# A change to a kernel

A Trainium2 kernel in raw Bass. Each change is traced through the code before it is run; then its result is given, and at the end why.

## The inputs

From the reference program:

~~~python
D_MODEL = 1024
BATCH = 1
SEQ = 2048
DEPTH = 1
DEC_BATCH = 8
DEC_SEQ = 8
PAST_LEN = 16384
PAGE_SIZE = 128
N_MEM = 256
MIX_WIDTH = 2 * D_MODEL
ML_WIDTH = D_MODEL
ML_HEADS = 4
ML_HEAD_DIM = ML_WIDTH // ML_HEADS
CONV_CH = D_MODEL // 2
CONV_K = 3
XA_WIDTH = D_MODEL // 2
XA_HEADS = 4
XA_HEAD_DIM = XA_WIDTH // XA_HEADS
CHUNK = 64
EPS = 1e-6
IN_SIZES = [ML_WIDTH] * 5 + [ML_HEADS, ML_HEADS] + [CONV_CH] * 4 + [XA_WIDTH] * 2
IN_COLS = sum(IN_SIZES)
kernel_name = "hybrid_mlstm_shortconv_memxattn_step"
_drawn_inputs = setup_inputs
def setup_inputs(seed: int = 0) -> dict:
    key = jax.random.key(seed)
    ks = jax.random.split(key, 20)
    nrm = jax.random.normal
    f32 = jnp.float32
    x_prompt = nrm(ks[0], (BATCH, SEQ, D_MODEL), f32)
    x_sample = nrm(ks[1], (DEC_BATCH, DEC_SEQ, D_MODEL), f32)
    state_mlstm_C = 0.05 * nrm(ks[2], (DEPTH, DEC_BATCH, ML_HEADS, ML_HEAD_DIM, ML_HEAD_DIM), f32)
    state_mlstm_n = 0.5 * nrm(ks[3], (DEPTH, DEC_BATCH, ML_HEADS, ML_HEAD_DIM), f32)
    state_mlstm_m = jax.random.uniform(ks[4], (DEPTH, DEC_BATCH, ML_HEADS), f32, 0.0, 4.0)
    state_conv = 0.5 * nrm(ks[5], (DEPTH, DEC_BATCH, CONV_K - 1, CONV_CH), f32)
    cache_mem_k = nrm(ks[6], (DEPTH, DEC_BATCH, N_MEM, XA_HEADS, XA_HEAD_DIM), f32)
    cache_mem_v = nrm(ks[7], (DEPTH, DEC_BATCH, N_MEM, XA_HEADS, XA_HEAD_DIM), f32)
    mem_prompt = nrm(ks[8], (BATCH, N_MEM, D_MODEL), f32)
    g_norm = 1.0 + 0.05 * nrm(ks[9], (DEPTH, D_MODEL), f32)
    w_in = nrm(ks[10], (DEPTH, D_MODEL, IN_COLS), f32) * D_MODEL ** -0.5
    forget_bias = jnp.tile(jnp.linspace(3.0, 6.0, ML_HEADS, dtype=f32), (DEPTH, 1))
    b_if = jnp.concatenate([0.1 * nrm(ks[11], (DEPTH, ML_HEADS), f32),
                            forget_bias + 0.1 * nrm(ks[12], (DEPTH, ML_HEADS), f32)], axis=-1)
    g_head = 1.0 + 0.05 * nrm(ks[13], (DEPTH, ML_WIDTH), f32)
    conv_w = nrm(ks[14], (DEPTH, CONV_K, CONV_CH), f32) * CONV_K ** -0.5
    conv_b = 0.02 * nrm(ks[15], (DEPTH, CONV_CH), f32)
    g_mem = 1.0 + 0.05 * nrm(ks[16], (DEPTH, D_MODEL), f32)
    w_mem_kv = nrm(ks[17], (DEPTH, D_MODEL, 2 * XA_WIDTH), f32) * D_MODEL ** -0.5
    w_out = nrm(ks[18], (DEPTH, MIX_WIDTH, D_MODEL), f32) * MIX_WIDTH ** -0.5
    g_final = 1.0 + 0.05 * nrm(ks[19], (D_MODEL,), f32)
    return {"x_prompt": x_prompt, "x_sample": x_sample,
            "state_mlstm_C": state_mlstm_C, "state_mlstm_n": state_mlstm_n,
            "state_mlstm_m": state_mlstm_m, "state_conv": state_conv,
            "cache_mem_k": cache_mem_k, "cache_mem_v": cache_mem_v,
            "mem_prompt": mem_prompt,
            "g_norm": g_norm, "w_in": w_in, "b_if": b_if, "g_head": g_head,
            "conv_w": conv_w, "conv_b": conv_b, "g_mem": g_mem, "w_mem_kv": w_mem_kv,
            "w_out": w_out, "g_final": g_final}
def setup_inputs(seed=0):
    import zlib
    import numpy as np
    out = dict(_drawn_inputs(seed))
    spreads = {}
    factors = {'g_head': 2.912, 'conv_b': 8.0, 'cache_mem_k': 3.737, 'cache_mem_v': 2.917}
    for name, (base, spread) in spreads.items():
        noise = np.random.default_rng([zlib.crc32(name.encode()), seed]).standard_normal(out[name].shape)
        drawn = base * np.exp(spread * noise) if base else spread * noise
        out[name] = __import__('jax').numpy.asarray(drawn.astype(out[name].dtype))
    for name, factor in factors.items():
        out[name] = (out[name] * factor).astype(out[name].dtype)
    return out
~~~

## The kernel

This version passes the check below. Parts that the changes do not touch are left out, as marked.

~~~python
from contextlib import ExitStack
import concourse.bass as bass
from concourse import mybir
F32 = mybir.dt.float32
F32R = mybir.dt.float32r
ALU = mybir.AluOpType
ACT = mybir.ActivationFunctionType
AX = mybir.AxisListType
P = 128
D = 1024
KD = D // P
T = 2048
DB, DT = 8, 8
TS = DB * DT
TT = T + TS
NT = T // P
H = 4
HD = 256
# ... lines 19 to 27 left out
KM = 8
WORK_PARTS = [(0, 1024), (1024, 1536), (1536, 2048)]
class Semaphores:
    def __init__(self, nc):
        self.nc, self.made, self.phase = nc, {}, 0
    def __getitem__(self, name):
        if name not in self.made:
            self.made[name] = self.nc.alloc_semaphore(f"{name}_{self.phase}")
# ... lines 36 to 41 left out
def wait(eng, sem, value):
    if isinstance(value, int) and value <= 0:
        return
    eng.wait_ge(sem, value)
def layer(nc, x_prompt, x_sample, st_C, st_n, st_m, st_conv, mem_k, mem_v, mem_prompt,
# ... lines 47 to 50 left out
    with ctx:
        S = Semaphores(nc)
# ... lines 53 to 55 left out
        def sb(c, name, shape, dt=F32, side="left"):
            return c.enter_context(nc.sbuf_tensor(name, shape, dt, side=side))
        w = dict(
            qk=dram("scr_qk", (16, P, TT)), xa=dram("scr_xa", (8, P, TT)), vo=dram("scr_vo", (16, P, TT)), z=dram("scr_z", (8, P, TT)),
# ... lines 60 to 65 left out
        bank = [ctx.enter_context(nc.psum_tensor(f"bank{i}", [P, 512], F32)) for i in range(8)]
        ident = sb(ctx, "ident", [P, P])
        columns = gate_columns(lambda *a: sb(ctx, *a))
        raw = sb(ctx, "raw", [P, KD, 512])
        work = sb(ctx, "work", [P, 2120])
        with ExitStack() as c:
            xf = sb(c, "xf", [P, 7, 4, HALF])
        with ExitStack() as c:
# ... lines 74 to 79 stand in the diff
            xh = sb(c01, "xh", [P, 7, 4, HALF], F32R)
            xl = sb(c01, "xl", [P, 7, 4, HALF], F32R)
            with ExitStack() as c:
                prep(nc, S, lambda *a: sb(c, *a), bank, ident, w, xf, xh, xl, raw, work, x_prompt, x_sample,
                     g_norm, mem_prompt, g_mem, w_mem_kv, w_in, mk_prompt, mv_prompt)
            with ExitStack() as c:
                project(nc, S, lambda *a: sb(c, *a), bank, ident, w, xf, convw, wstage, xh, xl, raw, work, columns, late, x_prompt, x_sample,
                        g_norm, w_in, w_out, b_if, g_head, conv_w, conv_b, st_conv, st_m, conv_prompt, conv_sample,
                        m_prompt, m_sample)
        S.phase_done()
        area = sb(ctx, "area", [P, AREA])
        nT = sb(ctx, "nT", [P, 2, DB * H])
        mask, smask = sb(ctx, "mask", [P, P]), sb(ctx, "smask", [P, 4 * DT])
        with ExitStack() as c:
# ... lines 94 to 104 stand in the diff
                sg=sb("sg", [P, 3, 2, H]))
def qk_tiles(raw):
    return raw.ap().rearrange("p k n -> p (k n)").rearrange("p (s f t) -> p s f t", s=2, f=16)
def late_weights(raw):
    return raw.ap().rearrange("p (k a) n -> p k (a n)", a=2)
# ... lines 110 to 123 left out
    at = a - PASS * s
# ... lines 125 to 133 left out
def prep(nc, S, sb, bank, ident, w, xf, xh, xl, raw, work, x_prompt, x_sample, g_norm, mem_prompt, g_mem,
# ... lines 135 to 141 left out
    sq = sb("sq", [P, D])
# ... lines 143 to 199 left out
    def _(act):
# ... lines 201 to 223 left out
        for i in range(4):
            act.wait_ge(S["kv_copied"], i + 1)
            st, kv = i // 2, i % 2
# ... lines 227 to 264 left out
    def _(pe):
        pe.wait_ge(S["ident_ready"], 1)
        done = [0]
# ... lines 268 to 314 left out
    at = FIRST_COLUMN[kind] + 2 * P * i
    return [(slice(0, 2 * P), rows[:, :, at:at + 2 * P])]
class Chain:
    def __init__(self, eng, sem, base=0):
        self.eng, self.sem, self.base, self.n = eng, sem, base, 0
# ... lines 320 to 365 left out
def project(nc, S, sb, bank, ident, w, xf, convw, wstage, xh, xl, raw, work, columns, late, x_prompt, x_sample, g_norm, w_in, w_out, b_if,
# ... lines 367 to 426 left out
        s, at = q // UNITS_A_PASS, place(q) - after
# ... lines 428 to 431 left out
        to, at = {"qk": (w["qk"], 2 * i), "v": (w["vo"], 2 * i), "o": (w["vo"], 8 + 2 * i), "z": (w["z"], 2 * i),
                  "qx": (w["xa"], 2 * i), "zx": (w["xa"], 4 + 2 * i), "cv": (w["yc"], i)}[kind]
# ... lines 434 to 445 left out
    def _(sp):
# ... lines 447 to 459 left out
        def store(q):
            if q < 0 or JOBS[q][1] == "gate":
                return
            kind, p = JOBS[q][1], CN.pair[q] % 2
            for n in stored_rows(kind)[::-1]:
                if kind in ("z", "zx"):
                    sp.wait_ge(S["post"], CN.posted[q][0] + 2 - n)
                elif kind == "cv":
                    sp.wait_ge(S["post"], CN.posted[q][0] + 1)
                else:
                    sp.wait_ge(S["out_dve"], 3 * CN.pair[q] + (2 if n else 3))
                    if n:
                        sp.wait_ge(S["out_pool"], CN.pair[q] + 1)
                sp.dma_start(dest(q, n), stage[:, p, n, :]).then_inc(late if q == N - 1 else S[f"stored{p}{n}"], 16)
# ... lines 474 to 576 left out
    def _(pool):
# ... lines 578 to 596 left out
        def add(q):
            if JOBS[q][1] == "gate":
                return
            r = CN.pair[q]
            pool.wait_ge(S["snap"], 4 * r + 4)
            before_write(pool, q, 1)
            pool.tensor_tensor(outputs(q)[1][1], snap[:, 3, :], snap[:, 1, :], ALU.add).then_inc(S["out_pool"], 1)
# ... lines 604 to 620 left out
        def sums(q):
# ... lines 622 to 624 left out
            done = sum(len(pieces(x + 1, i)) for x in range(s + 1) for i in range(6))
# ... lines 626 to 725 left out
    def _(act):
# ... lines 727 to 830 left out
        def squares(q):
# ... lines 832 to 839 left out
            done = turned_before(s, i)
# ... lines 841 to 876 left out
    def _(dve):
# ... lines 878 to 890 left out
        def evacuate(q, i):
# ... lines 892 to 896 left out
            out, src, add, n = {3: (c11, h, 0, 0), 5: (c12, g, 2, 1), 6: (c21, h, 3, 0)}[i]
# ... lines 898 to 992 left out
        def gate_chain(q, i):
# ... lines 994 to 1012 left out
            if (at, i) == (10, 4):
                ch.sync()
                dve.tensor_tensor_scan(gt[:, :], gi[:, :], gz[:, :], -3.0e38, ALU.max, ALU.add).then_inc(S["gate_scanned"], 1)
# ... lines 1016 to 1025 left out
            if (at, i) == (18, 2):
                ch.sync()
                dve.tensor_scalar(gz[:, :], gt[:, :], -1.0, None, ALU.mult).then_inc(S["gate_r"], 1)
                dve.tensor_tensor(gF[:, :], gF[:, :], gt[:, :], ALU.add).then_inc(S["gate_r"], 1)
            if (at, i) == (20, 1):
                dve.wait_ge(S["gate_ws"], 1)
                dve.tensor_scalar(gw[:, :], gw[:, :], K_SCALE, None, ALU.mult).then_inc(S["gate_ws_scaled"], 1)
        def norm(q):
# ... lines 1034 to 1041 left out
            dve.scalar_tensor_tensor(xin[:n, :], xin[:n, :], rs[:n, i:i + 1], gx[:n, :], ALU.mult,
                                     ALU.mult).then_inc(S["x_normed"], 1)
# ... lines 1044 to 1058 left out
        dve.memset(columns["sg"][:, 0:2], 0.0).then_inc(S["gate_set"], 1)
        dve.memset(columns["sg"][:, 2:3], 1.0).then_inc(S["gate_set"], 1)
# ... lines 1061 to 1076 left out
TILES = NT + 1
SAMPLE_JOBS = {7: 0, 11: 1}
AREA = 8200
def tile_slots(area):
    br = [area[:, at:at + 1024].rearrange("p (a h t) -> p a h t", a=2, h=H) for at in (0, 4096)]
    vo = area[:, 1024:3072].rearrange("p (f t) -> p f t", f=16)
    z = area[:, 3072:4096].rearrange("p (f t) -> p f t", f=8)
    v1 = [area[:, at:at + 1028].rearrange("p (h e) -> p h e", h=H) for at in (5120, 6148)]
    return br, vo, z, v1, area[:, 7176:8200]
def load_gates(sp, w, br, t, sem):
    c = slice(t * P, (t + 1) * P)
    sp.dma_start(br[t % 2][:, 0, :, :], w["negr"][:, c].partition_broadcast(P)).then_inc(sem, 16)
# ... lines 1089 to 1095 stand in the diff
    kraw = raw.ap().rearrange("p (b a) d -> p b a d", a=2)
    late_h, late_l = sb("x_wx_h", [P, 4, D], F32R), sb("x_wx_l", [P, 4, D], F32R)
    conv_h, conv_l = convw[:, 0], convw[:, 1]
    wxh, wxl = ([*(c[:, k, :] for k in range(4)), *(a[:, k, :] for k in range(4))]
                for c, a in ((conv_h, late_h), (conv_l, late_l)))
# ... lines 1101 to 1106 stand in the diff
    pr = four(area[:, 0:1024])
    pT = area[:, 1024:2048].rearrange("p (h s t) -> p h s t", h=H, s=2)
    mv = area[:, 2048:3072].rearrange("p (s e) -> p s e", s=2)
    xq = (xq0, four(area[:, 3072:3584]))
    xz = (four(area[:, 3584:4096]), four(area[:, 4096:4608]))
    yc = (yc0, four(area[:, 4608:5120]))
    xst = four(area[:, 5120:5632])
# ... lines 1114 to 1122 stand in the diff
        if t in SAMPLE_JOBS:
            jobs.append(("s", SAMPLE_JOBS[t]))
        jobs.append(("t", t))
    at = {job: n for n, job in enumerate(jobs)}
    s_at = [at["s", 0], at["s", 1]]
    def due(t):
        if t + 1 >= NT:
            return []
        return list(range(at["t", t] + 1, at["t", t + 1] + 1))
    WM_FIRST = 10
# ... lines 1133 to 1136 left out
    def width(t):
        return P if t < NT else TS
# ... lines 1139 to 1141 left out
    def _(sp):
# ... lines 1143 to 1150 left out
        def load_c(t):
            if 0 < t < TILES:
                wait(sp, S["cv_split"], t - 1)
                sp.dma_start(yc[t % 2][:, :, 0:width(t)], w["yc"][:, :, cols(t)].rearrange("f p t -> p f t")).then_inc(S[f"yc_loaded{t % 2}"], 16)
        def load_x(t):
            if t < TILES:
                wait(sp, S[f"acc_stored{t % 2}"], 16 * (t // 2))
                src = tile_rows(x_rows, t) if t < NT else x_smp
# ... lines 1159 to 1165 stand in the diff
        load_c(1)
        load_x(0)
        load_x(1)
        load_z(1)
        load_q(2)
        sp.dma_start(nrow[:, :], st_n[0].rearrange("b h d -> (b h) d")).then_inc(S["s_n_loaded"], 16)
        for t in range(TILES):
# ... lines 1173 to 1178 stand in the diff
            if t >= 1:
                store(t - 1)
                load_x(t + 1)
            if t == WM_FIRST:
                sp.wait_ge(S["s_K_turned"], 2 * DB)
                for a in range(2):
                    sp.dma_start(qk_tiles(raw)[:, a, :, :],
# ... lines 1186 to 1203 stand in the diff
        pool.memset(smask[:, :], 0.0).then_inc(S["mask_zero"], 1)
        pool.wait_ge(S["mask_zero"], 2)
        pool.affine_select(out=mask[:, :], in_=mask[:, :], compare_op=ALU.is_ge, fill=MASKED, base=0,
                           pattern=[[1, P]], channel_multiplier=-1).then_inc(S["mask_ready"], 1)
        pool.affine_select(out=smask[:, :], in_=smask[:, :], compare_op=ALU.is_ge, fill=MASKED, base=0,
                           pattern=[[32, 4], [1, DT]], channel_multiplier=-1).then_inc(S["mask_ready"], 1)
        pool.wait_ge(S["mask_ready"], 2)
        pool.affine_select(out=smask[:, :], in_=smask[:, :], compare_op=ALU.is_ge, fill=MASKED, base=0,
                           pattern=[[-32, 4], [0, DT]], channel_multiplier=1).then_inc(S["mask_ready"], 1)
        pool.wait_ge(S["mask_ready"], 3)
        for b in range(DB):
# ... lines 1215 to 1220 left out
            pool.dma_start(kraw[:, b % 4, :, :], mem_k[0, b].rearrange("(a s) h d -> s a (h d)", s=P)).then_inc(S[f"s_K_loaded{b % 4}"], 16)
            pool.dma_start(V[:, b, :, :], mem_v[0, b].rearrange("(a s) h d -> s a (h d)", s=P)).then_inc(S[f"s_V_loaded{b // 4}"], 16)
# ... lines 1223 to 1353 left out
    def _(act):
        def wx_high(k):
            act.activation(wxh[k], late_weights(raw)[:, k - 4, :], ACT.Copy).then_inc(S["wx_high"], 1)
        def conv_high(t):
            if t < TILES:
                wait(act, S[f"yc_loaded{t % 2}"], 16 * ((t + 1) // 2))
                wait(act, S["cv_used"], t)
                act.activation(yh[:, 0:4, 0:width(t)], yc[t % 2][:, :, 0:width(t)], ACT.Copy).then_inc(S["cv_high"], 1)
        def xa_high(t):
# ... lines 1363 to 1367 left out
            act.activation(yh[:, 4:8, 0:width(t)], xst[:, :, :] if t < NT else sy[:, :, :], ACT.Copy).then_inc(S["xa_high"], 1)
        def exps(n):
# ... lines 1370 to 1373 left out
            for g in range(4):
                act.activation(pr[:, g, :], bank[SCORE[g // 2]][:, (g % 2) * NM:(g % 2 + 1) * NM], ACT.Exp,
                               bias=nb[:, g:g + 1], scale=XA_SCALE, accum_out=sums[:, g:g + 1]).then_inc(S["exp_ready"], 1)
        def p_back(n):
            wait(act, S["pv_summed"], sum(k == "t" for k, _ in jobs[:n]))
            wait(act, S["s_pv_summed"], sum(k == "s" for k, _ in jobs[:n]))
            for i in range(2):
                act.wait_ge(S["p_turned"], 2 * n + i + 1)
                act.activation(pT[:, 2 * i:2 * i + 2, :, :],
                               bank[TURN[i]].ap().rearrange("p (h s t) -> p h s t", h=2, s=2), ACT.Copy).then_inc(S["pT_ready"], 1)
        def key_back(b, half):
            if 0 <= b < DB:
                act.wait_ge(S["s_K_turned"], 2 * b + half + 1)
                act.activation(KT[:, b, 2 * half:2 * half + 2, :], bank[SPARE].ap().rearrange("p (h s) -> p h s", h=2),
                               ACT.Copy).then_inc(S["s_KT_ready"], 1)
        def wm_high(k):
# ... lines 1390 to 1397 stand in the diff
        wx_high(5)
        wx_high(6)
        p_back(0)
# ... lines 1401 to 1403 left out
        for t in range(TILES):
# ... lines 1405 to 1409 left out
            for n in todo:
# ... lines 1411 to 1415 left out
                else:
# ... lines 1417 to 1419 left out
                    act.activation(pvs.rearrange("p j e -> p (j e)"), bank[PV][:, :], ACT.Copy).then_inc(S["s_pv_copied"], 1)
                    key_back(t - 1, 1)
            if not todo:
                key_back(t - 1, 1)
            if t == 0:
# ... lines 1425 to 1433 stand in the diff
        def wx_low(k):
            dve.wait_ge(S["wx_high"], k - 3)
            dve.tensor_tensor(wxl[k], late_weights(raw)[:, k - 4, :], wxh[k].bitcast(F32), ALU.subtract).then_inc(S["wx_low"], 1)
# ... lines 1437 to 1443 stand in the diff
                dve.wait_ge(S["cv_high"], t + 1)
                dve.tensor_tensor(yl[:, 0:4, 0:width(t)], yc[t % 2][:, :, 0:width(t)], yh[:, 0:4, 0:width(t)].bitcast(F32),
                                  ALU.subtract).then_inc(S["cv_split"], 1)
        def xa_low(t):
            dve.wait_ge(S["xa_high"], t + 1)
            src = xst[:, :, :] if t < NT else sy[:, :, :]
            dve.tensor_tensor(yl[:, 4:8, 0:width(t)], src, yh[:, 4:8, 0:width(t)].bitcast(F32),
                              ALU.subtract).then_inc(S["xa_split"], 1)
        def largest(n):
# ... lines 1453 to 1459 left out
            dve.tensor_scalar(nb[:, :], mx[:, :], -XA_SCALE, None, ALU.mult).then_inc(S["nb_ready"], 1)
        def normalise(n):
# ... lines 1462 to 1466 left out
            for g in range(4):
                dve.tensor_scalar(pr[:, g, :], pr[:, g, :], rsum[:, g:g + 1], None, ALU.mult).then_inc(S["p_ready"], 1)
        def gate(t):
# ... lines 1470 to 1472 left out
            dve.scalar_tensor_tensor(xst[:, :, :], bank[PV].ap().rearrange("p (h t) -> p h t", h=H), 0.5,
                                     xz[t % 2], ALU.mult, ALU.mult).then_inc(S["xa_gated"], 1)
        def gate_samples(i):
            dve.wait_ge(S["s_pv_turned"], i + 1)
            for j in range(4):
                c = slice((4 * i + j) * DT, (4 * i + j + 1) * DT)
                dve.scalar_tensor_tensor(sy[:, :, c], bank[SPARE].ap().rearrange("p (j h x) -> p j h x", j=4, h=H)[:, j, :, 0:DT],
                                         0.5, sxa[:, 4:8, c], ALU.mult, ALU.mult).then_inc(S["s_gated"], 1)
        def add(t):
            r = slice(0, width(t))
            dve.wait_ge(S[f"x_loaded{t % 2}"], 16 * (t // 2 + 1))
            for n in range(2):
                c = slice(512 * n, 512 * (n + 1))
                dve.wait_ge(S["out_summed"], 2 * t + n + 1)
                dve.tensor_tensor(res[r, t % 2, c], res[r, t % 2, c], bank[OUT[n]][r, :], ALU.add).then_inc(S["res_added"], 1)
# ... lines 1488 to 1492 left out
        wx_low(6)
        conv_low(1)
        largest(1)
# ... lines 1496 to 1502 stand in the diff
            xa_low(t)
            if t:
                conv_low(t + 1)
            todo = due(t)
            for n in todo:
                largest(n + 1)
# ... lines 1509 to 1517 stand in the diff
def front_of(t):
# ... lines 1519 to 1525 stand in the diff
    ACC = 3
    UNIT_LOADS = 12
    qk = qk_tiles(raw)
    gc, wsc, emc, wcb = (columns[x] for x in ("gc", "wsc", "emc", "wcb"))
    br, vo, z, v1, th0 = tile_slots(area)
    th = [th0, wide[:, 0:1024]]
# ... lines 1532 to 1535 left out
    acc = wide[:, 3072:6144].rearrange("p (a e) -> p a e", a=ACC)
    junk = wide[:, 6144:7168]
    sq, sz, sbr = (wide[:, at:at + 128].rearrange("p (r d x) -> p r d x", r=2, d=2) for at in (7168, 7296, 7424))
# ... lines 1539 to 1546 left out
    sC = sb("m_s_C", [P, 2, 4, 2, HE])
# ... lines 1548 to 1550 left out
    svo = [*(svo_wide[:, a * P:(a + 1) * P] for a in range(3)), svo_last[:, :]]
    skp = sb("m_s_kp", [P, 2, 2, P])
    snm, sW, ssw = (wide[:, at:at + SG] for at in (7552, 7584, 7616))
    sqs = wide[:, 7648:7712].rearrange("p (d x) -> p d x", d=2)
    sgc, swsc, semc = (columns["sg"][:, n] for n in range(3))
# ... lines 1556 to 1561 left out
    def width(t):
        return P if t < NT else TS
    def unit(u):
        return u // 4, u % 4
    def updates_before(t):
        return 8 * t + 8 * sum(back_of(x) is not None for x in range(t))
    def vo_bank(t, g):
# ... lines 1569 to 1574 stand in the diff
            if t >= NT:
                return
            p, c = t % 2, slice(t * P, (t + 1) * P)
            if t >= 2:
                sp.wait_ge(S["st_summed"], t - 1)
# ... lines 1580 to 1586 stand in the diff
                sp.wait_ge(S["vo_turned"], 4 * t)
                load_rows(sp, w, "vo", vo, t, S["vo_loaded"])
        def gates(t):
            if 0 < t < NT:
                sp.wait_ge(S["y_split"], 2 * t)
                load_rows(sp, w, "z", z, t, S["z_loaded"])
        def residual(s):
# ... lines 1594 to 1621 stand in the diff
            for d in range(2):
# ... lines 1623 to 1631 stand in the diff
        for t in range(NT):
            early(t + 2)
            residual(t)
            if back_of(t - 1) is not None:
# ... lines 1636 to 1645 stand in the diff
        sp.dma_start(n_prompt[0, 0].rearrange("h (a p) -> p h a", p=P), C[:, :, :, HD]).then_inc(S["state_stored"], 16)
        store_unit(UNITS - 1)
        sp.wait_ge(S["s_n_out"], 1)
        sp.dma_start(n_sample[0].rearrange("b h d -> (b h) d"), nrow[:, :]).then_inc(S["state_stored"], 16)
# ... lines 1650 to 1653 left out
    def _(pool):
        def ahead(t):
            if t >= NT:
                return
# ... lines 1658 to 1664 stand in the diff
            for h in range(H if t else 0):
                wait(pool, S["num_summed"], 4 * (t - 1) + h + 1 if t >= 2 else 0)
                pool.tensor_tensor(qs[:, 2 * h:2 * h + 2, :], qk[:, p, 2 * h:2 * h + 2, :],
                                   br[p][:, 1, h, :].unsqueeze(1).broadcast_to([P, 2, P]),
# ... lines 1669 to 1675 stand in the diff
            pool.tensor_tensor(sqs[:, :, :], sq[:, p, :, :], sbr[:, p, 1, :].unsqueeze(1).broadcast_to([P, 2, SG]),
                               ALU.mult).then_inc(S["s_qs_ready"], 1)
        steps = [0]
        def power(ready, value, ss, ms, out, scale, done):
            pool.wait_ge(S[ready], value)
            pool.tensor_scalar(ms, ss, scale, EPS, ALU.mult, ALU.add).then_inc(S["pool_step"], 1)
            steps[0] += 1
            pool.wait_ge(S["pool_step"], steps[0])
            n = out.shape[1]
            pool.tensor_tensor(out, ms, half[:, 0:n], ALU.pow).then_inc(S[done], 1)
# ... lines 1686 to 1692 stand in the diff
            ahead(t + 1)
            power("squares_ready", 4 * t + 4, ssq[:, :], msq[:, :], rinv[:, :], 0.25 / HD, "rinv_ready")
            if back_of(t) is not None:
                power("s_squared", back_of(t) + 1, sssq[:, :], smsq[:, :], srinv[:, :], 0.25 / HD, "s_rinv_ready")
# ... lines 1697 to 1703 left out
    def _(pe):
# ... lines 1705 to 1737 left out
        def update(t, j):
            wait(pe, S["C_updated"], updates_before(t) + j - 1)
            if j == 1:
                wait(pe, S["s_y_out"], 2 * units_before(t))
                if back_of(t) is not None:
                    pe.wait_ge(S["s_t1_ready"], back_of(t) + 1)
                    pe.wait_ge(S["s_den_copied"], back_of(t) + 1)
# ... lines 1745 to 1768 left out
        def turn_vo(t, a):
# ... lines 1770 to 1776 left out
            for i in range(8 * a, 8 * a + 8):
                b = vo_bank(t, i // 4)
                m = pe.transpose(bank[b][:, (i % 4) * P:(i % 4 + 1) * P], vo[:, i, :], ident[:, :])
# ... lines 1780 to 1786 stand in the diff
            m.then_inc(S["s_vo_turned"], 1)
        def turn_y(t):
            pe.wait_ge(S["y_ready"], 4 * t + 4)
# ... lines 1790 to 1797 left out
        def turn_n():
            pe.wait_ge(S["s_n_kept"], UNITS)
            pe.wait_ge(S["s_y_out"], 2 * UNITS)
            for d in range(2):
                m = pe.transpose(bank[SPARE][:DB * H, d * P:(d + 1) * P], nT[:, d, :], ident[:, :])
# ... lines 1803 to 1809 stand in the diff
                pe.transpose(bank[SPARE][:, d * P:(d + 1) * P], skp[:, p, d, :], ident[:, :])
            for d in range(2):
                m = pe.matmul(bank[SPARE][:, 2 * P:2 * P + SG], skp[:, p, d, :], sq[:, p, d, :], start=(d == 0), stop=(d == 1),
# ... lines 1813 to 1829 left out
        def unit_turn_y(t, u):
# ... lines 1831 to 1834 left out
            m.then_inc(S["s_y_turned"], 1)
# ... lines 1836 to 1873 left out
    def _(act):
# ... lines 1875 to 1880 left out
        def keys(t):
# ... lines 1882 to 1884 left out
            for h in range(H):
                act.wait_ge(S["k_turned"], 2 * t + h // 2 + 1)
                act.activation(kw[:, h, :], bank[1 + h // 2][:, (h % 2) * HD:(h % 2 + 1) * HD], ACT.Copy,
                               scale=wsc[:, h, t:t + 1]).then_inc(S["kw_ready"], 1)
        def squares(t):
# ... lines 1890 to 1892 left out
            for h in range(H):
                act.wait_ge(S["t1_ready"], 4 * t + h + 1)
                wait(act, S["squares_ready"], 4 * t + h)
                act.activation(junk[:, 0:HD], th[p][:, h * HD:(h + 1) * HD], ACT.Square,
                               scale=rden[:, h:h + 1], accum_out=ssq[:, h:h + 1]).then_inc(S["squares_ready"], 1)
        def out_square(s):
            r = slice(0, width(OUTS[s]))
            act.wait_ge(S["res_added"], 2 * s + 2)
            act.activation(junk[r, :], acc[r, s % ACC, :], ACT.Square, accum_out=oss[r, s:s + 1]).then_inc(S["out_squared"], 1)
        def vo_back(t):
            if t >= NT:
                return
            p = t % 2
            wait(act, S["dC_summed"], updates_before(t - 2) + 8 if t >= 2 else 0)
            for a in range(2):
                act.wait_ge(S["vo_turned"], 4 * t + a + 1)
                act.activation(v1[p][:, 2 * a:2 * a + 2, 0:HD], bank[vo_bank(t, a)].ap().rearrange("p (h e) -> p h e", h=2),
                               ACT.Copy).then_inc(S["v_ready"], 1)
            wait(act, S["y_turned"], 2 * (t - 1))
            for a in range(2):
                act.wait_ge(S["vo_turned"], 4 * t + a + 3)
                act.activation(th[p][:, 512 * a:512 * (a + 1)], bank[vo_bank(t, 2 + a)][:, :], ACT.Tanh,
                               scale=0.5).then_inc(S["th_ready"], 1)
        def unit_vo_back(u):
            p = u % 2
            act.wait_ge(S["s_vo_turned"], u + 1)
            if u == 0:
                act.wait_ge(S["s_cleared"], 1)
            wait(act, S["s_y_turned"], u - 1)
            for j in range(4):
                rows = slice(32 * j, 32 * j + DT)
                act.activation(sv[rows, p, j, 0:HD], bank[3][rows, 0:HD], ACT.Copy).then_inc(S["s_v_ready"], 1)
            act.activation(so[:, p, :], bank[3][:, HD:2 * HD], ACT.Tanh, scale=0.5).then_inc(S["s_vo_ready"], 1)
        def y_high(t):
            wait(act, S["out_summed"], 2 * t if t < NT - 1 else 2 * (NT - 1))
            for i in range(2):
                act.wait_ge(S["y_gated"], 2 * t + i + 1)
                act.activation(yh[:, 4 * i:4 * i + 4, :], z[:, 4 * i:4 * i + 4, :], ACT.Copy).then_inc(S["y_high"], 1)
        def store(s):
            t = OUTS[s]
            act.wait_ge(S["out_ready"], s + 1)
            dst = tile_rows(y_prompt[0], t) if t < NT else y_sample.rearrange("b t d -> (b t) d")
            act.dma_start(dst, acc[0:width(t), s % ACC, :]).then_inc(S[f"y_stored{s % ACC}"], 16)
        def unit_front(u):
# ... lines 1937 to 1943 left out
            act.activation(skw[:, :, :], bank[SPARE][:, 0:2 * P].rearrange("p (d x) -> p d x", d=2), ACT.Copy,
                           scale=swsc[:, i, h:h + 1]).then_inc(S["s_kw_ready"], 1)
# ... lines 1946 to 1955 left out
        for t in range(NT):
            u = back_of(t)
            weights(t + 1)
            if t >= 2:
                out_square(t - 2)
                act.wait_ge(S["out_squared"], t - 1)
# ... lines 1962 to 1974 left out
            if t >= 2:
                store(t - 2)
        act.wait_ge(S["s_y_out"], 2 * UNITS)
# ... lines 1978 to 1987 stand in the diff
    def _(dve):
        for tile in (skp.ap(), svo_wide, svo_last[:, :]):
            dve.memset(tile, 0.0).then_inc(S["s_padded"], 1)
        for p in range(2):
            dve.memset(v1[p][:, :, HD:HE], 1.0).then_inc(S["ones"], 1)
# ... lines 1993 to 1995 left out
        def score_weights(t):
# ... lines 1997 to 2001 left out
            dve.scalar_tensor_tensor(sw[:, :, :], bank[0].ap().rearrange("p (h t) -> p h t", h=H), K_SCALE, nm,
                                     ALU.mult, ALU.mult).then_inc(S["sw_ready"], 1)
        def add(s):
            r = slice(0, width(OUTS[s]))
            dve.wait_ge(S[f"acc_loaded{s % ACC}"], 16 * (s // ACC + 1))
            for n in range(2):
                c = slice(512 * n, 512 * (n + 1))
                dve.wait_ge(S["out_summed"], 2 * s + n + 1)
                dve.tensor_tensor(acc[r, s % ACC, c], acc[r, s % ACC, c], bank[OUT[n]][r, :], ALU.add).then_inc(S["res_added"], 1)
        def final_norm(s):
            r = slice(0, width(OUTS[s]))
            if s == 0:
                dve.wait_ge(S["gf_loaded"], 16)
            dve.wait_ge(S["out_rstd"], s + 1)
            dve.scalar_tensor_tensor(acc[r, s % ACC, :], acc[r, s % ACC, :], ors[r, s:s + 1], gf[r, :],
                                     ALU.mult, ALU.mult).then_inc(S["out_ready"], 1)
        def y_gate(t):
            wait(dve, S["z_loaded"], 16 * t)
            for i in range(2):
                zi = z[:, 4 * i:4 * i + 4, :]
                dve.wait_ge(S["y_turned"], 2 * t + i + 1)
                dve.tensor_tensor(zi, bank[3 + i].ap().rearrange("p (f t) -> p f t", f=4), zi,
                                  ALU.mult).then_inc(S["y_gated"], 1)
# ... lines 2025 to 2029 left out
        def first_half(t):
            p = t % 2
            dve.wait_ge(S["th_ready"], 2 * t + 2)
            for h in range(H):
# ... lines 2034 to 2036 left out
                dve.scalar_tensor_tensor(o, o, 1.0, bank[1 + h][:, 0:HD], ALU.add, ALU.mult).then_inc(S["t1_ready"], 1)
# ... lines 2038 to 2044 left out
        def update(t, j):
# ... lines 2046 to 2055 left out
            dve.scalar_tensor_tensor(c, c, decay, bank[DC[j % 2]][:, 0:HE], ALU.mult, ALU.add).then_inc(S["C_updated"], 1)
        def second_half(t):
# ... lines 2058 to 2060 left out
            ch.step(dve.scalar_tensor_tensor(coef[:, :], rden[:, :], 0.25, rinv[:, :], ALU.mult, ALU.mult))
            ch.sync()
            dve.wait_ge(S["t1_ready"], 4 * t + 4)
            for h in range(H):
                y = th[p][:, h * HD:(h + 1) * HD]
                dve.tensor_scalar(y, y, coef[:, h:h + 1], None, ALU.mult).then_inc(S["y_ready"], 1)
        def n_of(u):
# ... lines 2068 to 2074 stand in the diff
            wait(dve, S["s_num_summed"], u)
            dve.scalar_tensor_tensor(ssw[:, :], bank[SPARE][:, 2 * P:2 * P + SG], K_SCALE, sW[:, :],
                                     ALU.mult, ALU.mult).then_inc(S["s_sw_ready"], 1)
        def unit_first_half(u):
            (i, h), p = unit(u), u % 2
            dve.wait_ge(S["s_num_summed"], u + 1)
            dve.tensor_copy(sden[:, :], bank[SPARE][:, HD:HE]).then_inc(S["s_den_copied"], 1)
            dve.scalar_tensor_tensor(so[:, p, :], so[:, p, :], 1.0, bank[SPARE][:, 0:HD], ALU.add,
                                     ALU.mult).then_inc(S["s_t1_ready"], 1)
# ... lines 2084 to 2090 left out
        def unit_second_half(u):
# ... lines 2092 to 2097 left out
            dve.tensor_copy(n_of(u), sC[:, p, :, :, HD]).then_inc(S["s_n_kept"], 1)
            dve.wait_ge(S["s_t1_ready"], u + 1)
            dve.tensor_scalar(so[:, p, :], so[:, p, :], scoef[:, :], None, ALU.mult).then_inc(S["s_y_ready"], 1)
        def unit_y_gate(u):
            i, h = unit(u)
            dve.wait_ge(S["s_y_turned"], u + 1)
            for d in range(2):
                by_seq = sy[:, 2 * h + d, SG * i:SG * (i + 1)].rearrange("p (j t) -> p j t", j=4)
                dve.tensor_tensor(by_seq, bank[SPARE][:, d * P:(d + 1) * P].rearrange("p (j x) -> p j x", j=4)[:, :, 0:DT],
                                  sz[:, u % 2, d, :].rearrange("p (j t) -> p j t", j=4), ALU.mult).then_inc(S["s_y_out"], 1)
        score_weights(0)
        dve.wait_ge(S["s_cleared"], 1)
        for j in range(4):
            dve.memset(sv[32 * j:32 * j + DT, :, j, HD:HE], 1.0).then_inc(S["ones"], 1)
        for t in range(NT):
# ... lines 2113 to 2130 left out
            if u is not None:
                unit_y_gate(u)
            y_gate(t)
# ... lines 2134 to 2142 stand in the diff
        "w_out", "g_final"]
_OUTS = [(1, T, D), (DB, DT, D), (1, 1, H, HD, HD), (1, 1, H, HD), (1, 1, H), (1, 1, 2, CC), (1, 1, NM, H, XD),
         (1, 1, NM, H, XD), (1, DB, H, HD, HD), (1, DB, H, HD), (1, DB, H), (1, DB, 2, CC)]
def kernel(**inputs):
# ... lines 2147 to 2156 left out
~~~

## The check

Each version is built for the chip and then run in the instruction-level simulator with its race detector on. The run must end, and the outputs must be finite and agree with the reference within bounds. A version can fail by a data race, a semaphore race, a deadlock, NaN or inf, wrong values, a read of memory that it has not written, or a refusal by the build. The simulator fills memory that was never written with NaN and refuses most reads of bytes that still belong to an earlier tile.

## Change 1, to the kernel above

~~~diff
--- before.py
+++ after.py
@@ -74,6 +74,7 @@
             wide = sb(c, "m_wide", [P, 8 * D])
         convw = sb(ctx, "convw", [P, 2, 4, D], F32R)
         late = nc.alloc_semaphore("late_stored")
+        acc_late = nc.alloc_semaphore("last_sums_stored")
         with ExitStack() as c01:
             wstage = sb(c01, "wstage", [P, D])
             spare = sb(c01, "spare", [P, 640])
@@ -94,11 +95,11 @@
             kv = sb(c, "s_kv", [P, 16, D])
         wmh, wml = sb(ctx, "wm_h", [P, KM, D], F32R), sb(ctx, "wm_l", [P, KM, D], F32R)
         with ExitStack() as c:
-            attend(nc, S, lambda *a: sb(c, *a), bank, w, ident, raw, work, convw, late, area, nT, mask, smask, kv, wmh, wml, work[:, 2112:2120],
+            attend(nc, S, lambda *a: sb(c, *a), bank, w, ident, raw, work, convw, late, acc_late, area, nT, mask, smask, kv, wmh, wml, work[:, 2112:2120],
                    mem_k, mem_v, mv_prompt, w_out, x_prompt, x_sample, st_n)
         S.phase_done()
         with ExitStack() as c:
-            recur(nc, S, lambda *a: sb(c, *a), bank, w, ident, raw, work, wide, area, nT, mask, smask, columns, wmh,
+            recur(nc, S, lambda *a: sb(c, *a), bank, w, ident, raw, work, wide, acc_late, area, nT, mask, smask, columns, wmh,
                   wml, g_final, st_C, C_prompt, n_prompt, C_sample, n_sample, y_prompt, y_sample)
 def gate_columns(sb):
     return dict(gc=sb("gc", [P, H, NT]), wsc=sb("wsc", [P, H, NT]), emc=sb("emc", [P, H, NT]), wcb=sb("wcb", [P, H * NT]),
@@ -1089,7 +1090,7 @@
     sp.dma_start(br[t % 2][:, 1, :, :], w["a"][:, c].partition_broadcast(P)).then_inc(sem, 16)
 def load_rows(sp, w, name, tile, t, sem):
     sp.dma_start(tile, w[name][:, :, t * P:(t + 1) * P].rearrange("f p t -> p f t")).then_inc(sem, 16)
-def attend(nc, S, sb, bank, w, ident, raw, work, convw, late, area, nT, mask, smask, kv, wmh, wml, gh, mem_k, mem_v, mv_prompt, w_out,
+def attend(nc, S, sb, bank, w, ident, raw, work, convw, late, acc_late, area, nT, mask, smask, kv, wmh, wml, gh, mem_k, mem_v, mv_prompt, w_out,
            x_prompt, x_sample, st_n):
     KT = kv[:, 0:DB, :].rearrange("p b (h s) -> p b h s", h=H)
     V = kv[:, DB:2 * DB, :].rearrange("p b (a d) -> p b a d", a=2)
@@ -1101,6 +1102,7 @@
     res = sb("x_res", [P, 2, D])
     yh, yl = sb("x_yh", [P, KM, P], F32R), sb("x_yl", [P, KM, P], F32R)
     nrow = sb("x_nrow", [DB * H, HD])
+    wst_other = sb("x_wst", [P, D])
     def four(ap):
         return ap.rearrange("p (h t) -> p h t", h=4)
     mkT, xq0, yc0 = (four(work[:, a:b]) for a, b in WORK_PARTS)
@@ -1114,9 +1116,9 @@
     pvs = four(area[:, 5632:6144])
     sxa = area[:, 6144:6656].rearrange("p (f t) -> p f t", f=8)
     sy = four(area[:, 6656:6912])
-    wst = area[:, 6912:7936]
+    wst = (area[:, 6912:7936], wst_other[:, :])
     br, vo, z, _, _ = tile_slots(area)
-    mx, nb, sums, rsum = (sb("x_" + x, [P, H]) for x in ("mx", "nb", "sums", "rsum"))
+    mx, nb, sums, rsum = (work[:, 2048 + H * i:2048 + H * (i + 1)] for i in range(4))
     OUT, SCORE, TURN, PV, SPARE = (6, 7), (0, 1), (2, 3), 4, 5
     jobs = []
     for t in range(NT):
@@ -1159,7 +1161,8 @@
                 sp.dma_start(res[0:width(t), t % 2, :], src).then_inc(S[f"x_loaded{t % 2}"], 16)
         def store(t):
             sp.wait_ge(S["res_added"], 2 * t + 2)
-            sp.dma_start(w["acc"][t * P:t * P + width(t), :], res[0:width(t), t % 2, :]).then_inc(S[f"acc_stored{t % 2}"], 16)
+            done = acc_late if t >= NT - 1 else S[f"acc_stored{t % 2}"]
+            sp.dma_start(w["acc"][t * P:t * P + width(t), :], res[0:width(t), t % 2, :]).then_inc(done, 16)
         load_q(1)
         sp.dma_start(mv[:, :, :], mv_prompt[0, 0].rearrange("(a s) h d -> s a (h d)", s=P)).then_inc(S["values_loaded"], 16)
         load_z(0)
@@ -1173,6 +1176,11 @@
             load_q(t + 3)
             load_z(t + 2)
             load_c(t + 2)
+            for n in range(2):
+                k = 2 * (t - WM_FIRST) + n
+                if 0 <= k < KM:
+                    wait(sp, S["wm_low"], k - 1)
+                    sp.dma_start(wst[n], w_out[0, k * P:(k + 1) * P, :]).then_inc(S[f"wst_loaded{n}"], 16)
             if t == 2:
                 sp.wait_ge(late, 32)
                 sp.dma_start(sxa[:, :, :], w["xa"][:, :, T:TT].rearrange("f p t -> p f t")).then_inc(S["s_xa_loaded"], 16)
@@ -1186,18 +1194,16 @@
                                  w["qk"][:, :, a * P:(a + 1) * P].rearrange("f p t -> p f t")).then_inc(S["qk_loaded"], 16)
             if t == NT - 1:
                 sp.wait_ge(S["xa_gated"], NT)
+                sp.wait_ge(S["cv_split"], NT)
                 load_gates(sp, w, br, 0, S["first_loaded"])
+                load_gates(sp, w, br, 1, S["first_loaded"])
                 load_rows(sp, w, "vo", vo, 0, S["first_loaded"])
                 load_rows(sp, w, "z", z, 0, S["first_loaded"])
-            k = t - WM_FIRST + 1
-            if 0 <= k < KM:
-                wait(sp, S["wm_low"], k)
-                sp.dma_start(wst, w_out[0, k * P:(k + 1) * P, :]).then_inc(S["wst_loaded"], 16)
         store(NT)
         sp.wait_ge(S["qk_loaded"], 32)
-        sp.wait_ge(S["first_loaded"], 16 * 4)
-        sp.wait_ge(S["acc_stored0"], 16 * 9)
-        sp.wait_ge(S["acc_stored1"], 16 * 8)
+        sp.wait_ge(S["first_loaded"], 16 * 6)
+        sp.wait_ge(S["acc_stored0"], 16 * 8)
+        sp.wait_ge(S["acc_stored1"], 16 * 7)
     @block.gpsimd
     def _(pool):
         pool.memset(mask[:, :], 0.0).then_inc(S["mask_zero"], 1)
@@ -1390,8 +1396,8 @@
             if 0 <= k < KM:
                 if k == 0:
                     act.wait_ge(S["s_pv_summed"], 2)
-                act.wait_ge(S["wst_loaded"], 16 * (k + 1))
-                act.activation(wmh[:, k, :], wst, ACT.Copy, scale=gh[:, k:k + 1]).then_inc(S["wm_high"], 1)
+                act.wait_ge(S[f"wst_loaded{k % 2}"], 16 * (k // 2 + 1))
+                act.activation(wmh[:, k, :], wst[k % 2], ACT.Copy, scale=gh[:, k:k + 1]).then_inc(S["wm_high"], 1)
         conv_high(0)
         wx_high(4)
         exps(0)
@@ -1425,9 +1431,8 @@
                 act.wait_ge(S["s_n_turned"], 1)
                 act.activation(nT[:, :, :], bank[SPARE][:, 0:2 * DB * H].rearrange("p (d r) -> p d r", d=2),
                                ACT.Copy).then_inc(S["s_n_copied"], 1)
-            wm_high(t - WM_FIRST)
-            if t == NT:
-                wm_high(KM - 1)
+            for n in range(2):
+                wm_high(2 * (t - WM_FIRST) + n)
     @block.vector
     def _(dve):
         ch = Chain(dve, S["x_step"])
@@ -1437,7 +1442,7 @@
         def wm_low(k):
             if 0 <= k < KM:
                 dve.wait_ge(S["wm_high"], k + 1)
-                dve.scalar_tensor_tensor(wml[:, k, :], wst, gh[:, k:k + 1], wmh[:, k, :].bitcast(F32), ALU.mult,
+                dve.scalar_tensor_tensor(wml[:, k, :], wst[k % 2], gh[:, k:k + 1], wmh[:, k, :].bitcast(F32), ALU.mult,
                                          ALU.subtract).then_inc(S["wm_low"], 1)
         def conv_low(t):
             if t < TILES:
@@ -1496,7 +1501,7 @@
         normalise(1)
         wx_low(7)
         for t in range(TILES):
-            if t:
+            if t and len(due(t - 1)) < 2:
                 add(t - 1)
             if t < NT:
                 gate(t)
@@ -1509,9 +1514,9 @@
                 normalise(n + 1)
                 if jobs[n][0] == "s":
                     gate_samples(jobs[n][1])
-            wm_low(t - WM_FIRST)
-            if t == NT:
-                wm_low(KM - 1)
+                    add(t)
+            for n in range(2):
+                wm_low(2 * (t - WM_FIRST) + n)
         add(NT)
     ctx.close()
 UNITS = 8
@@ -1519,7 +1524,7 @@
     return t // 2 if t % 2 == 0 and t // 2 < UNITS else None
 def back_of(t):
     return t // 2 if t > 0 and t % 2 == 1 and t // 2 < UNITS else None
-def recur(nc, S, sb, bank, w, ident, raw, work, wide, area, nT, mask, smask, columns, wmh, wml, g_final, st_C, C_prompt,
+def recur(nc, S, sb, bank, w, ident, raw, work, wide, acc_late, area, nT, mask, smask, columns, wmh, wml, g_final, st_C, C_prompt,
           n_prompt, C_sample, n_sample, y_prompt, y_sample):
     HE = HD + 1
     SG = 4 * DT
@@ -1569,6 +1574,31 @@
         return (3, 4, 6, 7)[g] if t == 0 else (3, 4, 1, 2)[g]
     def units_before(t):
         return sum(back_of(x) is not None for x in range(t))
+    def unit_loads(u):
+        if u == 0:
+            return S["first_unit_loaded"], 16 * UNIT_LOADS
+        return S[f"unit_loaded{u % 2}"], 16 * UNIT_LOADS * ((u + 1) // 2)
+    def load_unit(dma, u):
+        if u >= UNITS:
+            return
+        (i, h), p = unit(u), u % 2
+        c = slice(T + SG * i, T + SG * (i + 1))
+        sem = unit_loads(u)[0]
+        wait(dma, S[f"s_stored{p}"], 32 * (u // 2))
+        wait(dma, S["s_y_turned"], u - 1)
+        wait(dma, S["s_vo_turned"], u)
+        for d in range(2):
+            at = slice(d * P, (d + 1) * P)
+            dma.dma_start(sC[:, p, :, d, 0:HD], st_C[0, 4 * i:4 * i + 4, h, at, :].rearrange("b p e -> p b e")).then_inc(sem, 16)
+            dma.dma_start(skp[:, p, d, :].rearrange("p (j x) -> p j x", j=4)[:, :, 0:DT],
+                         w["qk"][8 + 2 * h + d, :, c].rearrange("p (j t) -> p j t", j=4)).then_inc(sem, 16)
+        dma.dma_start(sq[:, p, :, :], w["qk"][2 * h:2 * h + 2, :, c].rearrange("f p t -> p f t")).then_inc(sem, 16)
+        dma.dma_start(sbr[:, p, 0, :], w["negr"][h:h + 1, c].partition_broadcast(P)).then_inc(sem, 16)
+        dma.dma_start(sbr[:, p, 1, :], w["a"][h:h + 1, c].partition_broadcast(P)).then_inc(sem, 16)
+        for a in range(4):
+            dma.dma_start(svo[a].rearrange("p (j x) -> p j x", j=4)[:, :, 0:DT],
+                         w["vo"][8 * (a // 2) + 2 * h + a % 2, :, c].rearrange("p (j t) -> p j t", j=4)).then_inc(sem, 16)
+        dma.dma_start(sz[:, p, :, :], w["z"][2 * h:2 * h + 2, :, c].rearrange("f p t -> p f t")).then_inc(sem, 16)
     @block.sync
     def _(sp):
         def early(t):
@@ -1580,7 +1610,7 @@
                 wait(sp, S["qs_ready"], 4 * (t - 2))
                 sp.dma_start(qk[:, p, :, :], w["qk"][:, :, c].rearrange("f p t -> p f t")).then_inc(S[f"qk_loaded{p}"], 16)
                 sp.wait_ge(S["nm_ready"], t - 1)
-            if t:
+            if t >= 2:
                 load_gates(sp, w, br, t, S[f"br_loaded{p}"])
         def values(t):
             if 0 < t < NT:
@@ -1594,28 +1624,9 @@
             if s < TILES:
                 p, t = s % ACC, OUTS[s]
                 wait(sp, S[f"y_stored{p}"], 16 * (s // ACC))
+                if t >= NT - 1:
+                    sp.wait_ge(acc_late, 32)
                 sp.dma_start(acc[0:width(t), p, :], w["acc"][t * P:t * P + width(t), :]).then_inc(S[f"acc_loaded{p}"], 16)
-        def load_unit(u):
-            if u >= UNITS:
-                return
-            (i, h), p = unit(u), u % 2
-            c = slice(T + SG * i, T + SG * (i + 1))
-            sem = S[f"unit_loaded{p}"]
-            wait(sp, S[f"s_stored{p}"], 32 * (u // 2))
-            wait(sp, S["s_y_turned"], u - 1)
-            wait(sp, S["s_vo_turned"], u)
-            for d in range(2):
-                at = slice(d * P, (d + 1) * P)
-                sp.dma_start(sC[:, p, :, d, 0:HD], st_C[0, 4 * i:4 * i + 4, h, at, :].rearrange("b p e -> p b e")).then_inc(sem, 16)
-                sp.dma_start(skp[:, p, d, :].rearrange("p (j x) -> p j x", j=4)[:, :, 0:DT],
-                             w["qk"][8 + 2 * h + d, :, c].rearrange("p (j t) -> p j t", j=4)).then_inc(sem, 16)
-            sp.dma_start(sq[:, p, :, :], w["qk"][2 * h:2 * h + 2, :, c].rearrange("f p t -> p f t")).then_inc(sem, 16)
-            sp.dma_start(sbr[:, p, 0, :], w["negr"][h:h + 1, c].partition_broadcast(P)).then_inc(sem, 16)
-            sp.dma_start(sbr[:, p, 1, :], w["a"][h:h + 1, c].partition_broadcast(P)).then_inc(sem, 16)
-            for a in range(4):
-                sp.dma_start(svo[a].rearrange("p (j x) -> p j x", j=4)[:, :, 0:DT],
-                             w["vo"][8 * (a // 2) + 2 * h + a % 2, :, c].rearrange("p (j t) -> p j t", j=4)).then_inc(sem, 16)
-            sp.dma_start(sz[:, p, :, :], w["z"][2 * h:2 * h + 2, :, c].rearrange("f p t -> p f t")).then_inc(sem, 16)
         def store_unit(u):
             (i, h), p = unit(u), u % 2
             sp.wait_ge(S["C_updated"], updates_before(2 * u + 1) + 16)
@@ -1623,9 +1634,6 @@
                 at = slice(d * P, (d + 1) * P)
                 sp.dma_start(C_sample[0, 4 * i:4 * i + 4, h, at, :].rearrange("b p e -> p b e"),
                              sC[:, p, :, d, 0:HD]).then_inc(S[f"s_stored{p}"], 16)
-        early(1)
-        sp.wait_ge(S["s_padded"], 3)
-        load_unit(0)
         values(1)
         sp.dma_start(swcb[:, :, :], w["wc"][H * NT:].rearrange("(h b) -> h b", h=H).partition_broadcast(P)).then_inc(S["s_gates_loaded"], 16)
         sp.dma_start(gf[:, :], row_bcast(g_final, P)).then_inc(S["gf_loaded"], 16)
@@ -1636,10 +1644,10 @@
                 store_unit(back_of(t - 1))
             values(t + 2)
             if t == 0:
-                load_unit(1)
+                load_unit(sp, 1)
             gates(t + 1)
             if back_of(t - 1) is not None:
-                load_unit(back_of(t - 1) + 2)
+                load_unit(sp, back_of(t - 1) + 2)
         residual(NT)
         sp.wait_ge(S["C_updated"], updates_before(NT))
         sp.dma_start(C_prompt[0, 0].rearrange("h (a p) e -> p h a e", p=P), C[:, :, :, 0:HD]).then_inc(S["state_stored"], 16)
@@ -1658,7 +1666,7 @@
             p = t % 2
             if t >= 2:
                 pool.wait_ge(S[f"qk_loaded{p}"], 16 * (t // 2))
-            wait(pool, S[f"br_loaded{p}"], 32 * ((t + 1) // 2))
+            wait(pool, S[f"br_loaded{p}"], 32 * (t // 2))
             wait(pool, S["sw_ready"], t)
             pool.tensor_tensor(nm[:, :, :], br[p][:, 0, :, :], mask[:, :].unsqueeze(1).broadcast_to([P, H, P]),
                                ALU.add).then_inc(S["nm_ready"], 1)
@@ -1669,7 +1677,7 @@
                                    ALU.mult).then_inc(S["qs_ready"], 1)
         def ahead_unit(u):
             p = u % 2
-            pool.wait_ge(S[f"unit_loaded{p}"], 16 * UNIT_LOADS * (u // 2 + 1))
+            pool.wait_ge(*unit_loads(u))
             wait(pool, S["s_w_ready"], u)
             pool.tensor_tensor(snm[:, :], sbr[:, p, 0, :], smask[:, :], ALU.add).then_inc(S["s_nm_ready"], 1)
             wait(pool, S["s_num_summed"], u)
@@ -1686,7 +1694,10 @@
         def out_norm(t):
             power("out_squared", t + 1, oss[:, t:t + 1], oms[:, t:t + 1], ors[:, t:t + 1], 1.0 / D, "out_rstd")
         ahead(0)
+        pool.wait_ge(acc_late, 32)
         pool.memset(sv.ap(), 0.0).then_inc(S["s_cleared"], 1)
+        pool.wait_ge(S["s_padded"], 3)
+        load_unit(pool, 0)
         pool.wait_ge(S["s_cleared"], 1)
         pool.wait_ge(S["set"], 2)
         for t in range(NT):
@@ -1780,7 +1791,7 @@
                 if i % 4 == 3:
                     m.then_inc(S["vo_turned"], 1)
         def unit_turn_vo(u):
-            pe.wait_ge(S[f"unit_loaded{u % 2}"], 16 * UNIT_LOADS * (u // 2 + 1))
+            pe.wait_ge(*unit_loads(u))
             pe.wait_ge(S["v_ready"], 2 * (2 * u + 1) + 2)
             for a in range(4):
                 m = pe.transpose(bank[3][:, a * P:(a + 1) * P], svo[a], ident[:, :])
@@ -1803,7 +1814,7 @@
             m.then_inc(S["s_n_back"], 1)
         def unit_front(t, u):
             p = u % 2
-            pe.wait_ge(S[f"unit_loaded{p}"], 16 * UNIT_LOADS * (u // 2 + 1))
+            pe.wait_ge(*unit_loads(u))
             wait(pe, S["C_updated"], updates_before(t + 1))
             wait(pe, S["s_y_out"], 2 * units_before(t))
             for d in range(2):
@@ -1978,10 +1989,14 @@
         act.activation(syh[:, :, :], sy[:, :, :], ACT.Copy).then_inc(S["s_y_high"], 1)
         act.wait_ge(S["s_n_back"], 1)
         act.activation(nrow[:, :], bank[SPARE][:DB * H, 0:HD], ACT.Copy).then_inc(S["s_n_out"], 1)
-        for s in range(NT - 2, TILES):
-            out_square(s)
-            act.wait_ge(S["out_squared"], s + 1)
-            store(s)
+        out_square(NT - 2)
+        out_square(NT - 1)
+        act.wait_ge(S["out_squared"], NT)
+        store(NT - 2)
+        out_square(NT)
+        act.wait_ge(S["out_squared"], NT + 1)
+        store(NT - 1)
+        store(NT)
         for p in range(ACC):
             act.wait_ge(S[f"y_stored{p}"], 16 * len(range(p, TILES, ACC)))
     @block.vector
@@ -2068,7 +2083,7 @@
             i, h = unit(u)
             return nT.ap().rearrange("p d (b h) -> p b d h", h=H)[:, 4 * i:4 * i + 4, :, h]
         def unit_weights(u):
-            dve.wait_ge(S[f"unit_loaded{u % 2}"], 16 * UNIT_LOADS * (u // 2 + 1))
+            dve.wait_ge(*unit_loads(u))
             dve.tensor_copy(sC[:, u % 2, :, :, HD], n_of(u)).then_inc(S["s_n_set"], 1)
             dve.wait_ge(S["s_kw_ready"], u + 1)
             dve.wait_ge(S["s_w_ready"], u + 1)
@@ -2134,9 +2149,12 @@
             y_low(t)
         dve.wait_ge(S["s_y_high"], 1)
         dve.tensor_tensor(syl[:, :, :], sy[:, :, :], syh[:, :, :].bitcast(F32), ALU.subtract).then_inc(S["s_y_split"], 1)
-        for s in range(NT - 2, TILES):
-            add(s)
-            final_norm(s)
+        add(NT - 2)
+        add(NT - 1)
+        final_norm(NT - 2)
+        add(NT)
+        final_norm(NT - 1)
+        final_norm(NT)
     ctx.close()
 _INS = ["x_prompt", "x_sample", "state_mlstm_C", "state_mlstm_n", "state_mlstm_m", "state_conv", "cache_mem_k",
         "cache_mem_v", "mem_prompt", "g_norm", "w_in", "b_if", "g_head", "conv_w", "conv_b", "g_mem", "w_mem_kv",
~~~

### Trace

1. The hunks, in diff order.
- `layer`: new semaphore `acc_late`, passed to `attend` and `recur`.
- `attend` buffers: new `x_wst` [P, D]; `wst` becomes a pair; `mx, nb, sums, rsum` move to `work[:, 2048:2064]`.
- `store(t)`: for t = 15 and 16 it increments `acc_late`.
- sp: two `wst` loads per trip; `br[1]` is preloaded; the final waits change.
- act and dve: two `wm_high`/`wm_low` per trip; `add(t)` moves on sample trips.
- `recur`: `load_unit` takes an engine, unit 0 loads from pool under `first_unit_loaded`; `early(1)` goes; `br_loaded` counts change; `residual` waits on `acc_late`.
- Tail: `out_square`, `store`, `add` and `final_norm` are reordered.

2. Space during `attend`, per partition. `raw` 16384, `work` 8480, `convw` 32768, `area` 32800: 90432. `wmh` and `wml` 65536: 155968. `x_wx_h/l` 32768, `res` 8192, `yh/yl` 8192, `nrow` 1024, `x_wst` 4096: 210240. `ident` 512, `nT` 256, `mask` 512, `smask` 128, columns 768 + 256 + 96: 212768. The limit is about 212,800, so the printed buffers leave almost nothing. `kv` and `wide` belong to contexts that are closed and reused. It fits as far as the printed lines show.

3. Do the four small columns collide in `work`? `WORK_PARTS` ends at 2048 and `gh` is 2112:2120. The range 2048:2064 meets neither. Whether project's last stored stage lies there is in omitted lines.

4. `wst` slots. At t = 10, k = 0 and 1 load with no positive wait. At t = 11, k = 2 waits `wm_low` >= 1 before refilling slot 0, and k = 3 waits 2. At t = 13, k = 6 and 7 wait 5 and 6. The readers wait `16 * (k // 2 + 1)`: for k = 7 that is 64 on slot 1, its fourth load. `wm_low(k-2)` follows `wm_high(k-2)`, so both readers have finished. One load per slot semaphore is in flight.

5. Does sp's wait for `wm_low` at t = 11 close a cycle? It needs dve's trip 10. That trip's `add(10)` needs `x_loaded0`, issued by `load_x(10)` in sp trip 9. `conv_low(11)` uses `load_c(11)` from trip 9, and `load_z` and `load_q` run ahead. No printed edge returns to sp trip 11. In `add(t)` on trips 6 and 10, `due` has two jobs; the next trip skips `add`, so each tile is added once. PE's place for `out_summed` is omitted.

6. `wm_high(0)` waits `s_pv_summed` >= 2 because `wmh` may lie over `kv`. The second sample job is in trip 10, before the trailing `wm_high`, so no act self-wait arises.

7. Preload of `br[1]`, `area[4096:5120]`, over `xz[1]` and `yc[1]`. `xa_gated` >= 16 covers gate(15). `cv_split` >= 16 covers conv_low(15), which follows conv_high(15). Tile 16 uses `yc[0]` at 608 words and up of `work`. `first_loaded` is six DMAs: 2 + 2 + 1 + 1, matching 16 * 6. Correction: `yc[0]` is `work[:, 1536:2048]`; the conclusion stands.

8. `acc_stored`: parity 0 is t = 0..14, eight; parity 1 is t = 1..13, seven. The final waits match, and `load_x(16)` waits 128 on parity 0. `acc_late` collects exactly 32, and every wait asks for 32, the full total.

9. The last two stores outlive `attend`, so `res` is still being read. `res` starts 32768 bytes into the freed context. Pool waits `acc_late` before clearing `sv` and loading unit 0. Unit 1, on sp, waits `s_vo_turned` >= 1; PE increments that after `first_unit_loaded`, hence after `acc_late` and `s_padded`. The dve memsets of `skp` and `svo` run unguarded; lines 1539-1550 omit sizes. `sC` (16448 bytes) precedes `skp`, so `skp` probably lies past `res`, but the print does not settle it.

10. Unit counts. u = 0: 192 on `first_unit_loaded`; u = 1: 192 on `unit_loaded1`; u = 2: 16 * 12 * 1 on `unit_loaded0`; u = 3: 16 * 12 * 2. The list issues 4 + 3 + 4 + 1 = 12 DMAs. `br_loaded`: t = 2 wants 32, t = 3 wants 32, t = 4 wants 64. These agree with loads beginning at t = 2.

11. The dve tail: `add(14)`, `add(15)`, `final_norm(14)`, `add(16)`, `final_norm(15)`, `final_norm(16)`. The `acc` slots are 2, 0, 1, all distinct. `residual(16)` waits for the store of s = 13, issued in trip 15. Pool's `out_norm(14)` needs `out_squared` 15 and then gives `out_rstd`. Act reaches that after `out_square(14)`, whose need is `res_added` 30. There is no cycle.

12. The act tail: `out_square(NT - 2)` is followed directly by `out_square(NT - 1)`. Each runs `act.activation(junk[r, :], acc[r, s % ACC, :], ACT.Square, ...)`, so both write the same `junk`. The old tail had `act.wait_ge(S["out_squared"], s + 1)` between every pair. Is anything left that orders the two writes?
- The only wait between them is `res_added` >= 32, from dve's `add(15)`.
- `add(15)` follows `add(14)` and waits `acc_loaded0` and `out_summed`. Neither printed source needs `out_square(14)`: residual(15) waits for the store of s = 12, and `final_norm(14)`, which does need it, now comes after `add(15)`.
- `s_y_high` and `s_n_out` are issued before `out_square(14)`, so a path through them orders nothing after it.
- The new wait for `out_squared` >= 16 stands after the second square, and protects only `out_square(16)`.

13. Does a same-engine overwrite need a wait here? ScalarE's queue is strict FIFO, yet the Trainium skill (VectorE: DVE Perf Modes) reports a ScalarE accumulator output read stale by the next op with no semaphore, so FIFO issue is not a completion fence. It does not state the write-after-write case. The kernel's own `squares` holds `wait(act, S["squares_ready"], 4 * t + h)` between writes of `junk[:, 0:HD]` whose accumulators are separate columns; the shared `junk` is the visible reason. The loop's `out_squared` wait does the same. Rows overlap in at least 0:64 even if one of the two tiles is the sample tile.

14. Weighing. Counts, slots, the preload and the space close on printed lines. The guard of `res` through `sv` and unit 0 closes in part. The unordered pair of `junk` writes stands on every schedule, because no printed semaphore path from the first square reaches the second. The values would be unaffected, since `junk` is never read, so the forecast is a report from the race detector in the tail of `recur`. The doubt left is whether the detector counts two in-order writes of one engine.

Verdict before the run: it fails with a data race (chance of passing: 27 in 100).

### Result

The version failed with a data race.

~~~text
RaceCondition: Single-core race (core 0)
WRITE(m_wide) without proper synchronization with prior op WRITE(m_wide) which is Activation instruction #1804, but this WRITE is only synchronized with Activation instructions through #1802.
Prior Instruction I-26344 : ACT Activation wait:S[res_added_2]>=30 out=[dt.float32@m_wide_set+6144:[[8192, 128], [1, 1024]], dt.float32@m_wide_set+7758:[[8192, 128], [1, 1]]] in=[dt.float32@m_wide_set+5120:[[8192, 128], [1, 1024]], 0, 1, 0] func=ActivationFunctionType.Square  update:S[out_squared_2]++1
Current Instruction I-26346 : ACT Activation wait:S[res_added_2]>=32 out=[dt.float32@m_wide_set+6144:[[8192, 64], [1, 1024]], dt.float32@m_wide_set+7759:[[8192, 64], [1, 1]]] in=[dt.float32@m_wide_set+3072:[[8192, 64], [1, 1024]], 0, 1, 0] func=ActivationFunctionType.Square  update:S[out_squared_2]++1
~~~

## Trying a fix

Step 12 found it: I-26344 is `out_square(14)` (wait 30, input 5120, slot 2) and I-26346 is `out_square(15)` (wait 32, input 3072, slot 0, 64 rows); both write `junk` at 6144. The repair must put the first square's completion, `out_squared` >= 15, between them.

~~~diff
--- before.py
+++ after.py
@@ -1991,4 +1991,5 @@
         act.activation(nrow[:, :], bank[SPARE][:DB * H, 0:HD], ACT.Copy).then_inc(S["s_n_out"], 1)
         out_square(NT - 2)
+        act.wait_ge(S["out_squared"], NT - 1)
         out_square(NT - 1)
         act.wait_ge(S["out_squared"], NT)
~~~

The square of s = 14 is the fifteenth increment of `out_squared`, so the new wait for `NT - 1` orders the second write of `junk` after it. The third square already waits for 16. The increment precedes the wait on the same engine and needs no later work, so no cycle appears. Space and counts stay as they were. The remaining risk is a later fault in the reordered tail, where some lines of PE and pool are left out. Chance of passing: 91 in 100.

The patched version passed the check.

The run confirms that `act.wait_ge(S["out_squared"], NT - 1)` orders the two squares and that no later fault stops the version; the patched version was not run on a chip. It cures the reported pair with one completion wait and adds no order elsewhere. The reordered tail stays. The printed lines show no other place to mend. The unit-load and preload hunks were not tested alone.

## Why change 1 failed

The rule, from the message, is that the second of two overlapping writes by Activation instructions must be ordered after the first one's completion, by a direct wait, by a chain of waits or by an explicit drain. Before the change, `act.wait_ge(S["out_squared"], s + 1)` stood between the squares of the tail, as a like wait does in the loop.

On a chip only the checker objects: no printed line reads `junk`, the accumulator columns differ, and the Trainium skill (TensorE: Matmul & The Clock Gate) calls ScalarE strict FIFO.

The trace in hindsight. Step 12 decided it. Step 7 says "Tile 16 uses `yc[0]` at 608 words and up of `work`"; the slot is `work[:, 1536:2048]`, as the same step then corrects.

Step 9's "probably lies past `res`" is a guess over left-out sizes. The patched version keeps those dve memsets, and the simulator reported nothing there. Steps 3 and 5 also lean on omitted lines. The failing run settles step 14's doubt: the detector does count these two in-order writes of ScalarE. The trace named no definite second fault, and the passing run showed none.

To carry over. When a tail is reordered so that two calls of one helper off TensorE become adjacent, list every scratch buffer that both write, here the unread output of an accumulating activation, and check that a wait on the first call's completion, direct or through a chain of waits, or an explicit drain still orders the second.
